# A change to a kernel

A Trainium2 kernel in raw Bass. Each change is traced through the code before it is run; then its result is given, and at the end why.

## The inputs

From the reference program:

~~~python
D_MODEL = 2048
BATCH = 1
SEQ = 512
DEPTH = 2
GRID_W = 64
CTX_LEN = 256
D_MIX = D_MODEL
D_CONV = D_MIX // 4
D_ATTN = D_MIX // 2
D_POOL = D_MIX // 4
N_HEADS = 8
V_DIM = D_ATTN // N_HEADS
QK_DIM = V_DIM // 2
ATTN_SCALE = QK_DIM ** -0.5
Q_BLOCK = 128
CONV_W = 3
POOL_WINDOWS = (2, 4, 8, 16)
N_POOL_GROUPS = 4
POOL_GROUP = D_POOL // N_POOL_GROUPS
ROPE_THETA = 10000.0
LN_EPS = 1e-5
RMS_EPS = 1e-5
DEEPNORM_ALPHA = (2 * DEPTH) ** 0.25
DEEPNORM_BETA = (8 * DEPTH) ** -0.25
SPLIT_SIZES = (D_CONV, D_CONV, D_CONV, D_CONV, D_ATTN, D_ATTN, D_ATTN, D_ATTN, D_POOL, D_POOL)
SPLIT_POINTS = tuple(int(s) for s in np.cumsum(SPLIT_SIZES)[:-1])
D_IN = sum(SPLIT_SIZES)
ATT_K_OFF = 4 * D_CONV + D_ATTN
ATT_V_END = 4 * D_CONV + 3 * D_ATTN
DEPTH_2 = 1
D_MIX_2 = D_MODEL
HEAD_DIM = 64
D_ATTN_2 = D_MIX_2 // 2
D_CONV_2 = D_MIX_2 - D_ATTN_2
N_Q_HEADS = D_ATTN_2 // HEAD_DIM
N_KV_HEADS = 4
GQA_GROUP = N_Q_HEADS // N_KV_HEADS
D_KV = N_KV_HEADS * HEAD_DIM
def setup_inputs(seed=0):
    out = dict(first_inputs(seed))
    for name, value in second_inputs(seed + 1).items():
        if name != "x":
            out[name + "_2"] = value
    return out
def setup_inputs(seed=0):
    import zlib
    import numpy as np
    out = dict(_drawn_inputs(seed))
    spreads = {}
    factors = {'ctx': 4.619,
     'b_mod': 6.473,
     'lam_q1': 8.0,
     'lam_k1': 8.0,
     'lam_q2': 8.0,
     'lam_k2': 8.0,
     'subln_g': 52.34,
     'pool_scale': 58.128,
     'sinks_2': 21.111,
     'rel_bias_2': 3.016}
    for name, (base, spread) in spreads.items():
        noise = np.random.default_rng([zlib.crc32(name.encode()), seed]).standard_normal(out[name].shape)
        drawn = base * np.exp(spread * noise) if base else spread * noise
        out[name] = __import__('jax').numpy.asarray(drawn.astype(out[name].dtype))
    for name, factor in factors.items():
        out[name] = (out[name] * factor).astype(out[name].dtype)
    return out
~~~

## The kernel

This version passes the check below. Parts that the changes do not touch are left out, as marked.

~~~python
import math
from contextlib import ExitStack
import numpy as np
import concourse.bass as bass
from concourse import mybir
F32 = mybir.dt.float32
F32R = mybir.dt.float32r
BF16 = mybir.dt.bfloat16
ALU = mybir.AluOpType
ACT = mybir.ActivationFunctionType
AX_X = mybir.AxisListType.X
P = 128
D = 2048
KT = D // P
SEQ, CTX = 512, 256
# ... lines 16 to 49 left out
TILE0 = {}
_at = 0
for _n, _i, _t in STREAM:
    TILE0[_n] = _at
# ... lines 54 to 72 left out
class At:
    def __init__(self, c, k=0, i=0):
        if isinstance(i, int):
            c, k, i = c + k * i, 0, 0
        self.c, self.k, self.i = c, k, i
    def __add__(self, n):
        return At(self.c + n, self.k, self.i)
    def __sub__(self, n):
        return self + -n
    @property
    def odd(self):
        assert self.k % 2 == 0
        return self.c % 2
    @property
    def half(self):
        assert self.k % 2 == 0
        return At(self.c // 2, self.k // 2, self.i)
    def times(self, n):
        return At(self.c * n, self.k * n, self.i)
    @property
    def val(self):
        return self.i * self.k + self.c if self.k else self.c
def build(nc, A, out):
    with ExitStack() as ctx:
# ... lines 97 to 110 left out
        h_hi = sb("h_hi", KT * SEQ, F32R)
        h_lo = sb("h_lo", KT * SEQ, F32R)
        xy = sb("xy", KT * SEQ)
# ... lines 114 to 141 left out
        S = psum("S", 2048)
        pv = psum("pv", 512)
# ... lines 144 to 164 left out
        whole_glu = (S[:, 2 * SEQ:3 * SEQ], S[:, 3 * SEQ:4 * SEQ])
# ... lines 166 to 224 left out
        hhi_done = sem("hhi_done")
        hlo_done = sem("hlo_done", 2)
# ... lines 227 to 260 left out
        n_ready = sem("n_ready")
# ... lines 262 to 283 left out
        rest_done = sem("rest_done", 2)
# ... lines 285 to 291 left out
        def shown(s, n):
            n = (n if isinstance(n, At) else At(n)) + credits[id(s)]
            assert n.c > 0 or n.k, "a wait for nothing"
            return n.val
# ... lines 296 to 298 left out
        def vec(name, c=0, n=1):
            a = VEC_AT[name]
            return vecs[:, bass.ds(c + a, n)]
# ... lines 302 to 314 left out
        def early_x(k):
            return tile(xy, k, SEQ)
        def tile(t, k, T):
            return t[:, bass.ds(k * SEQ, T)]
        UPPER = KT * CTX
        H_FROM = {"c.h": 0, "c.y": UPPER, "kv1": UPPER}
        def inputs(c, t, k):
            T = CTX if c in H_FROM else SEQ
            return t[:, bass.ds(k * T + H_FROM.get(c, 0), T)]
# ... lines 324 to 328 left out
        def u_padded(is_x):
            T = SEQ if is_x else CTX
            L = T + 2 * PAD
            return xy[:, U_AT[is_x]:U_AT[is_x] + 4 * L].rearrange("p (g l) -> p g l", l=L)
# ... lines 333 to 335 left out
        def part(c, k, T=SEQ):
            return xy[:, bass.ds(k * CTX + KT * CTX, CTX)] if c == "c" else tile(xy, k, T)
        def norm_buffers(c):
            if c == "c":
                return kb[:, 0:CTX], qb[:, 0:CTX], pv, [vtok[:, CTX * n:CTX * (n + 1)] for n in range(4)]
            return t2, t1, misc, [ev[0]] + [work[:, 3072 + SEQ * n:3072 + SEQ * (n + 1)] for n in range(3)]
        def loop(eng, first, last, body):
            with eng.Fori(first, last) as i:
                body(i)
# ... lines 345 to 347 left out
        H_AT = {"c.h": 0, "c.y": 16, "a.h": 32, "a.y": 48, "kv1": 64, "b.h": 80, "b.y": 96, "g.h": 112,
# ... lines 349 to 351 left out
        LN_AT = {"c": 0, "a": 16, "b": 32, "cln": 48, "g": 56}
# ... lines 353 to 357 left out
        CONV0 = {"c": 0, "a": 4, "b": 8, "glu": 12}
# ... lines 359 to 361 left out
        def j_at(phase, i, p=0):
            t = {n: t for n, _, t in STREAM}[phase]
            return At(TILE0[phase] + p, t, i)
        def a_at(phase, i, p=0):
            if phase == "pw":
                return At(TILE0["pw"] - EARLY + p, 4, i)
# ... lines 368 to 372 left out
        def _(sp):
# ... lines 374 to 395 left out
            for e in range(M0_STEPS):
# ... lines 397 to 407 left out
                sp.dma_start(xy[:, s * D:(s + 1) * D], A["wm0"][e:e + 1]).then_inc(m0_landed[s], 16)
# ... lines 409 to 424 left out
            for phase in ("glu", "kv2", "attn2", "pw", "out2"):
# ... lines 426 to 440 left out
        def _(pool):
# ... lines 442 to 524 left out
            def store(c, dst, count):
                pool.wait_ge(x_ready, shown(x_ready, count))
                pool.dma_start(dst, xy3 if c != "c" else xy[:, KT * CTX:].rearrange("p (k t) -> p k t", t=CTX))\
                    .then_inc(x_st, 16)
            grant(pool, rest_done)
# ... lines 530 to 547 left out
            pool.wait_ge(hlo_done, shown(hlo_done, H_AT["c.h"] + KT))
# ... lines 549 to 581 left out
            loop(pool, 0, N_HEADS, kv1_store)
            store("a", x1_d, 32)
            loop(pool, 0, 4, lambda i: mods("bconv", i))
            pool.wait_ge(k_st, shown(k_st, 2 * 16 * N_HEADS))
            pool.wait_ge(v_st, shown(v_st, 2 * 16 * N_HEADS))
            pool.wait_ge(x_st, shown(x_st, 32))
            pool.wait_ge(dve_phase, shown(dve_phase, after("bconv")))
            c_row(2)
            head_step("b")
            pool.wait_ge(dve_phase, shown(dve_phase, after("bhead")))
            pool_weights(1)
# ... lines 593 to 599 stand in the diff
                pool.wait_ge(x_ready, shown(x_ready, 32 + n))
                pool.dma_start(x2_d[:, first:last], xy3[:, first:last]).then_inc(u_place if first == 8 else x_st, 16)
            pool.wait_ge(dve_phase, shown(dve_phase, after("kv2")))
            def biases(i):
                pool.wait_ge(b_used, shown(b_used, At(0, 1, i)))
                pool.sem_inc(pool_step, 1)
                for e in range(2):
                    rows = bass.AP(bias_d.tensor, i * (2 * P * 384) + (e * P * 384 + BLOCK - 1), [[383, P], [1, 256]])
                    pool.dma_start(ev[1][:, 256 * e:256 * e + 256], rows).then_inc(b_ld, 16)
            loop(pool, 0, 8, biases)
            pool.wait_ge(x_st, shown(x_st, 64))
# ... lines 611 to 613 left out
            for h in range(2):
                pool.wait_ge(last_rest_ready, shown(last_rest_ready, h + 1))
                for k in range(8, KT):
                    x = tile(xy, k, SEQ)[:, TOKENS[h]]
                    nc.gpsimd.tensor_tensor(x, x, t1[:, TOKENS[h]], ALU.subtract).then_inc(last_rest_done, 1)
                if h == 0:
                    for k in range(POOL_FIRST, KT):
                        x = tile(xy, k, SEQ)[:, TOKENS[0]]
                        pool.wait_ge(n_ready, shown(n_ready, LN_AT["g"] + k + 1))
                        nc.gpsimd.tensor_scalar(x, x, vec("ln_g2", k), vec("ln_b2", k), ALU.mult, ALU.add)\
                            .then_inc(pool_out, 1)
        @block.scalar
        def _(act):
            def f(out, in_, func=ACT.Copy, **kw):
                return nc.scalar.activation(out, in_, func, **kw)
# ... lines 629 to 643 left out
            def modulate_pair(c, src, T, scale, bias, i, normed=None, to=whole):
                for s in range(2):
                    k = i * 2 + s
                    if normed is not None:
                        act.wait_ge(n_ready, shown(n_ready, At(normed + s + 1, 2, i)))
                    if s == 0 or normed is not None:
                        act.wait_ge(hlo_done, shown(hlo_done, At(H_AT[c] + s - 1, 2, i)))
                        f(to[s][:, 0:T], src(k), ACT.Identity, scale=scale(k), bias=bias(k))
                    f(inputs(c, h_hi, k), src(k), ACT.Identity, scale=scale(k), bias=bias(k)).then_inc(hhi_done, 1)
            def modulate(c, src, T, scale, bias, first=0, last=KT, normed=None, to=whole):
                loop(act, first // 2, last // 2, lambda i: modulate_pair(c, src, T, scale, bias, i, normed, to))
            def split_y(c, T, first=0, last=KT):
                def body(i):
                    for s in range(4):
                        f(tile(h_hi, i * 4 + s, T), part(c, i * 4 + s, T)).then_inc(hhi_done, 1)
                loop(act, first // 4, last // 4, body)
            def half_and_tanh(x, half, th):
                f(half, x, ACT.Copy, scale=0.5)
                return f(th, x, ACT.Tanh, scale=0.5)
# ... lines 663 to 691 left out
            def heads(c):
# ... lines 693 to 695 left out
                def inverse_root(i):
# ... lines 697 to 700 left out
                    f(t2[:, 0:T], misc[:, 0:T], ACT.Ln, scale=1.0 / P, bias=eps[:, 0:1]).then_inc(var_ready, 1)
                    act.drain()
                    f(t2[:, 0:T], t2[:, 0:T], ACT.Exp, scale=-0.5).then_inc(sd_done, 1)
                def exps(i, p):
# ... lines 705 to 707 left out
                    for m in range(2):
                        e = f(maps[m][:, 0:NK], S[:, 1024 * m:1024 * m + NK], ACT.Exp,
                              bias=small[:, m:m + 1], accum_out=small[:, 2 + m:3 + m])
                    e.then_inc(exp_done, 1)
                def projected(i, p):
# ... lines 713 to 721 left out
                    if p == 0:
                        f(ev[0][:, 0:T], x, scale=QK ** -0.5).then_inc(acc_free, 1)
# ... lines 724 to 736 left out
                def squared(i, osq):
                    act.wait_ge(pv_done, shown(pv_done, At(h0, 1, i)))
                    f(osq[:, 0:T], pv[:, 0:T], ACT.Square).then_inc(osq_done, 1)
# ... lines 740 to 843 left out
            def y_high(c, n):
                k = FIRST_OUT[c][n]
                T = TOK[c]
                f(inputs("c.y", h_hi, k) if c == "c" else tile(h_hi, k, T), part(c, k, T)).then_inc(hhi_done, 1)
# ... lines 848 to 875 left out
            def project_out(c, phase, which):
                T = TOK.get(c, SEQ)
                def body(i, split=True):
                    for p in range(4):
# ... lines 880 to 884 left out
                        f(ev[p][:, 0:T], acc[a.odd][:, 0:T], scale=mod(which, 2, i * 4 + p)).then_inc(acc_free, 1)
# ... lines 886 to 922 left out
            def inverse_deviation(c, to=t2):
                act.wait_ge(dev_ready, shown(dev_ready, ST_NO[c] + 1))
                f(t2[:], t2[:], ACT.Ln, bias=eps[:, 0:1])
                act.drain()
                f(to[:], t2[:], ACT.Exp, scale=-0.5).then_inc(ln_sd, 1)
# ... lines 928 to 933 left out
            def deviation(c, T, count):
# ... lines 935 to 937 left out
                f(var[:, 0:T], bank[:, 0:T], ACT.Ln, scale=1.0 / (count * P), bias=eps[:, 0:1])
                act.drain()
                f(var[:, 0:T], var[:, 0:T], ACT.Exp, scale=-0.5).then_inc(ln_sd, 1)
            def norm_affine(c, T, layer, first=0, last=KT):
                def body(i):
                    act.wait_ge(n_ready, shown(n_ready, At(LN_AT[c] + 1, 1, i)))
                    f(part(c, i, T), part(c, i, T), ACT.Identity, scale=vec(f"ln_g{layer}", i),
                      bias=vec(f"ln_b{layer}", i)).then_inc(x_ready, 1)
# ... lines 946 to 948 left out
            f(t1[:, 0:48], vec("c0", 0, 48), ACT.Tanh, scale=0.5).then_inc(setup_act, 1)
# ... lines 950 to 956 left out
            def early_high(q):
# ... lines 958 to 962 left out
                for n in range(4):
                    k = 4 * q + n
                    f(h_hi[:, x_place(n)], x_quarters[q % 2][:, n, :], scale=mod(0, 1, k)).then_inc(e_hi, 1)
                    f(h_hi[:, ctx_place(n)], ctx_tile(k), scale=mod(1, 1, k)).then_inc(e_hi, 1)
# ... lines 967 to 1002 left out
            for c, layer, l in (("c", 0, 0), ("a", 0, 0), ("b", 2, 1)):
                T = TOK[c]
                which = {"c": 1, "a": 0, "b": 2}[c]
                if c == "a":
                    act.wait_ge(x_land, shown(x_land, 8 * KT))
                    hi(At(TILE0["aconv"] + 1))
                    act.wait_ge(tile_done, shown(tile_done, TILE0["aconv"]))
                    act.wait_ge(r_done, shown(r_done, 16))
                    modulate("a.h", late_x, SEQ, *by_set(0), KT // 2, KT)
                if c == "b":
                    hi(At(TILE0["bconv"] + 1))
                    act.wait_ge(tile_done, shown(tile_done, TILE0["bconv"]))
                    modulate("b.h", early_x, SEQ, *by_set(2), KT // 2, KT)
                conv(c)
                heads(c)
                if c == "b":
                    pooling(c)
                    act.wait_ge(tile_done, shown(tile_done, TILE0[c + "out"]))
# ... lines 1021 to 1024 left out
                if c == "a":
                    hi(At(TILE0["kv1"] + 1), (1,))
# ... lines 1027 to 1050 left out
                    inverse_deviation("a")
                    for i in range(1, 5):
                        kv1_norm(i)
                    act.drain()
                    for i in range(5, 7):
                        kv1(i, early=True)
                    kv1(7)
                if c == "b":
                    hi(At(TILE0["glu"] + 1), (1,))
                    log_and_exp()
                    act.wait_ge(rest_ready, shown(rest_ready, 1))
# ... lines 1062 to 1068 stand in the diff
                f(tile(xy, c + 8, SEQ), work[:, 0:SEQ], ACT.Identity, scale=vec("dw", c * TAPS), bias=vec("dw_b", c))
                f(t2[:], work[:, 1:1 + SEQ], scale=vec("dw", c * TAPS + 1)).then_inc(taps_begun, 1)
            def glu(i, first=False):
                if not first:
                    act.wait_ge(x_st, shown(x_st, 64))
                for p in range(6):
                    ch, q = p // 3, p % 3
                    j, a = j_at("glu", i, p), a_at("glu", i, p)
                    hi_next(j, p, first)
                    if q == 0 and (ch or not first):
                        if first:
                            act.wait_ge(u_place, shown(u_place, 16))
                        first_taps(i * 2 + (ch - 1), At(ch, 2, i))
                    elif q < 2:
                        act.wait_ge(conv_done, shown(conv_done, At(CONV0["glu"] + ch, 2, i)))
# ... lines 1084 to 1087 left out
                    if q == 0:
                        f(ev[0][:], x, scale=0.5).then_inc(acc_free, 1)
                    elif q == 1:
                        f(evt[:], x, ACT.Tanh, scale=0.5).then_inc(acc_free, 1)
# ... lines 1092 to 1095 left out
            glu(0, first=True)
            loop(act, 1, 4, glu)
# ... lines 1098 to 1112 left out
            def conv_silu(i):
                us = [tile(xy, i * 2 + (6 + s), SEQ) for s in range(2)]
                for s in range(2):
                    act.wait_ge(n_ready, shown(n_ready, At(LN_AT["cln"] + s - 1, 2, i)))
                    act.wait_ge(u2_ready, shown(u2_ready, At(s - 3, 2, i)))
                    f(us[s], us[s], ACT.Identity, scale=vec("cln_g", i * 2 + (s - 2)), bias=vec("cln_b", i * 2 + (s - 2)))
# ... lines 1119 to 1126 left out
            def pw_input(k):
                act.wait_ge(half_done, shown(half_done, j_at("attn2", 7, 1) + 1))
                f(tile(h_hi, 8 + k, SEQ), tile(xy, 8 + k, SEQ)).then_inc(hhi_done, 1)
            def attn2(i, proj=True, attn=True, silu=False, gate=True):
                for p in range(2):
# ... lines 1132 to 1134 left out
                    if not attn and p == 0:
                        value_columns(1)
                        act.wait_ge(conv_done, shown(conv_done, CONV0["glu"] + 8))
# ... lines 1138 to 1141 left out
                    if attn and p == 0:
                        for e in range(2):
                            act.wait_ge(m2_ready, shown(m2_ready, At(e - 1, 2, i)))
                            o = 8 + 12 * e
                            for b in range(4):
                                s = s2[e][:, 256 * b + (P if b == 0 else 0):256 * (b + 1)]
                                f(s, s, ACT.Exp, bias=small[:, o + b:o + b + 1],
                                  accum_out=small[:, o + 4 + b:o + 5 + b])
                            f(small[:, o + 8:o + 12], small[:, o:o + 4], ACT.Exp,
                              bias=sink[:, bass.ds(i * 2 + (e - 2), 1)]).then_inc(e2_done, 1)
# ... lines 1152 to 1160 left out
                    if proj and p == 0:
                        act.wait_ge(tile_done, shown(tile_done, j + 1))
                        f(qb[:], acc[a.odd][:, :], scale=QK ** -0.5).then_inc(acc_free, 1)
# ... lines 1164 to 1174 left out
            def pw(i):
                for t in range(2):
                    j = j_at("pw", i, t)
                    hi(j + 1)
                    for s in range(2):
# ... lines 1180 to 1187 left out
                        f(ev[s][:], acc[a.odd][:, :], ACT.Identity,
                          bias=vec("b_pw", i * 4 + m)).then_inc(acc_free, 1)
                for s in range(4):
                    f(tile(h_hi, i * 4 + s, SEQ), tile(xy, i * 4 + s, SEQ)).then_inc(hhi_done, 1)
            loop(act, 0, 2, pw)
            act.wait_ge(dve_phase, shown(dve_phase, after("pw")))
            act.wait_ge(tile_done, shown(tile_done, TILE0["out2"]))
            split_y("g", SEQ, KT // 2, KT)
            project_out("g", "out2", 4)
            hi(At(TILE0["out2"] + KT - 1))
            for k in (6, 7):
                act.wait_ge(old_ready, shown(old_ready, 8 * ST_NO["g"] + k + 1))
                act.wait_ge(ssq_added, shown(ssq_added, 16 * ST_NO["g"] + k + 3))
                f(ev[(k + 6) % 4][:], tile(xy, k, SEQ), ACT.Square).then_inc(ssq_ready, 1)
            def new_square(h, m):
# ... lines 1203 to 1205 left out
                f(ev[n % 4][:, TOKENS[h]], tile(xy, 14 + m, SEQ)[:, TOKENS[h]], ACT.Square).then_inc(ssq_ready, 1)
            def last_inverse(h):
# ... lines 1208 to 1210 left out
                f(t2[:, TOKENS[h]], t2[:, TOKENS[h]], ACT.Ln, bias=eps[:, 0:1])
                act.drain()
                f(last_dev[h], t2[:, TOKENS[h]], ACT.Exp, scale=-0.5).then_inc(ln_sd, 1)
            def last_affine(h, first, last):
                for k in range(first, last):
                    x = tile(xy, k, SEQ)[:, TOKENS[h]]
                    act.wait_ge(n_ready, shown(n_ready, LN_AT["g"] + KT * h + k + 1))
                    f(x, x, ACT.Identity, scale=vec("ln_g2", k), bias=vec("ln_b2", k)).then_inc(x_ready, 1)
# ... lines 1219 to 1227 left out
        def _(pe):
            mm = nc.tensor.matmul
            def product(o, j, ks, w_k0=0, split_before=None, beside=None, at=0, beside_n=3, stride=None):
                for n, k in enumerate(ks):
# ... lines 1232 to 1235 left out
                    if split_before is not None:
                        pe.wait_ge(hlo_done, shown(hlo_done, split_before + k + 1))
# ... lines 1238 to 1240 left out
                    mm(o, w_hi[:, w], h_hi[:, x], start=n == 0, stop=False)
                    mm(o, w_hi[:, w], h_lo[:, x], start=False, stop=False)
                    last = mm(o, w_lo[:, w], h_hi[:, x], start=False, stop=n == len(ks) - 1)
# ... lines 1244 to 1251 left out
            def pair_block(o, j, h, t, k, at=0):
# ... lines 1253 to 1255 left out
                if t == 0:
                    pe.wait_ge(hlo_done, shown(hlo_done, h + k + 1))
                w = slice(jt.odd * D + k * P, jt.odd * D + (k + 1) * P)
                x = slice(k * T + at, (k + 1) * T + at)
                mm(o[t], w_hi[:, w], h_hi[:, x], start=k == 0, stop=False)
                mm(o[t], w_hi[:, w], h_lo[:, x], start=False, stop=False)
                last = mm(o[t], w_lo[:, w], h_hi[:, x], start=False, stop=k == KT - 1)
# ... lines 1263 to 1266 left out
            def first_context_tiles():
                o = (acc[0][:, 0:CTX], acc[1][:, 0:CTX])
                pe.wait_ge(u_evac, shown(u_evac, 2))
                for t in range(2):
                    for k in range(KT):
                        pair_block(o, j_at("cconv", 0, 0), H_AT["c.h"], t, k)
            def early_block(q, t, n, of_x):
# ... lines 1274 to 1284 left out
                mm(o, w_hi[:, w], h_hi[:, x], start=begins, stop=False, skip_group_check=not of_x)
                mm(o, w_hi[:, w], h_lo[:, x], start=False, stop=False, skip_group_check=not of_x)
                last = mm(o, w_lo[:, w], h_hi[:, x], start=False, stop=ends, skip_group_check=not of_x)
# ... lines 1288 to 1308 left out
            def mod0_step(e, slot):
# ... lines 1310 to 1314 left out
                for q in range(4):
                    k = 4 * part_k + q
                    last = mm(to[32 * q:32 * (q + 1), :], csil0[:, 32 * k:32 * (k + 1)],
                              xy[:, slot * D + MC * q:slot * D + MC * (q + 1)], start=part_k == 0, stop=part_k == 3)
# ... lines 1319 to 1338 left out
            def conv(c):
                phase = c + "conv"
                def body(g, ctx_norm=None, first=False):
                    if first and c != "c":
                        first_pair(j_at(phase, g, 0), a_at(phase, g, 0), TOK[c], H_AT[c + ".h"],
# ... lines 1344 to 1502 left out
            def project_out(c, phase, last_head=None):
                T = TOK.get(c, SEQ)
                def first_tile():
# ... lines 1506 to 1509 left out
                    for n, k in enumerate(FIRST_OUT[c]):
# ... lines 1511 to 1514 left out
                        pe.wait_ge(hlo_done, shown(hlo_done, H_AT[c + ".y"] + n + 1))
# ... lines 1516 to 1570 left out
            def mean(c, T):
                pe.wait_ge(rsum_ready, shown(rsum_ready, LN_NO[c] + 1))
                mm(pv[:, 0:T], ones[:], t1[:, 0:T], start=True, stop=True).then_inc(mean_done, 1)
# ... lines 1574 to 1626 left out
            def glu(i, first=False):
# ... lines 1628 to 1630 left out
                    weight_tile(j_at("glu", i, p), a_at("glu", i, p), SEQ, h2)
# ... lines 1632 to 1718 left out
        def _(dve):
            tt, ts, stt = nc.vector.tensor_tensor, nc.vector.tensor_scalar, nc.vector.scalar_tensor_tensor
# ... lines 1721 to 1726 left out
            def lo(j, halves=(0, 1)):
                for h in halves:
                    dve.wait_ge(hi_done, shown(hi_done, j.times(2) + (h + 1)))
                    s = slice(j.odd * D + h * D // 2, j.odd * D + (h + 1) * D // 2)
                    tt(w_lo[:, s], raw[:, s], w_hi[:, s].bitcast(F32), ALU.subtract).then_inc(lo_done, 1)
# ... lines 1732 to 1736 left out
            def modulated(c, T, i, to=whole):
                for s in range(2):
                    dve.wait_ge(hhi_done, shown(hhi_done, At(H_AT[c] + s + 1, 2, i)))
                    tt(inputs(c, h_lo, i * 2 + s), to[s][:, 0:T], inputs(c, h_hi, i * 2 + s).bitcast(F32),
                       ALU.subtract).then_inc(hlo_done, 1)
# ... lines 1742 to 1747 left out
            def modulate(c, src, T, scale, bias, first=0, last=KT):
                loop(dve, first // 2, last // 2, lambda i: modulate_pair(c, src, T, scale, bias, i))
            def split_y(c, T, first=0, last=KT):
                loop(dve, first // 4, last // 4, lambda i: split_four(c, T, i))
            def split_four(c, T, i):
                for s in range(4):
                    k = i * 4 + s
                    dve.wait_ge(hhi_done, shown(hhi_done, At(H_AT[c] + s + 1, 4, i)))
                    tt(tile(h_lo, k, T), part(c[0], k, T), tile(h_hi, k, T).bitcast(F32),
                       ALU.subtract).then_inc(hlo_done, 1)
# ... lines 1758 to 1861 left out
            def heads(c, l):
# ... lines 1863 to 1868 left out
                def head_norm(i):
# ... lines 1870 to 1873 left out
                    stt(y, t2[:, 0:T], vec(f"subln{l}"), y, ALU.mult, ALU.mult).then_inc(y_done, 1)
# ... lines 1875 to 1936 left out
                def step(i, proj=True, attn=True, norm=True):
                    for p in range(4):
# ... lines 1939 to 1947 left out
                        if proj and p == 3:
# ... lines 1949 to 1959 left out
                            tt(k_lo[:, SEQ:NK], k_raw, k_hi[:, SEQ:NK].bitcast(F32), ALU.subtract)
# ... lines 1961 to 1967 left out
                            for _, y, hi, low in qk:
                                last = tt(low[:, 0:SEQ], y[:], hi[:, 0:SEQ].bitcast(F32), ALU.subtract)
# ... lines 1970 to 1978 left out
                    elif c == "a":
# ... lines 1980 to 1984 left out
                        lo(j_at("aout", 0, 1))
# ... lines 1986 to 2004 left out
                if phase == "bhead":
                    one_plus((4,))
                    up, shift = modc[:, 48 * 4 + 16:48 * 4 + 32], modc[:, 48 * 4:48 * 4 + 16]
                    tt(vec("c0", 0, KT), vec("ln_g1", 0, KT), up, ALU.mult)
                    tt(vec("c1", 0, KT), vec("ln_b1", 0, KT), up, ALU.mult)
                    dve.drain()
                    tt(vec("c1", 0, KT), vec("c1", 0, KT), shift, ALU.add)
# ... lines 2012 to 2024 left out
            def early_pool(n):
                if n:
# ... lines 2027 to 2030 left out
                    ts(to, early_mix[:, 0:T], vec("pool_s0", g), None, ALU.mult).then_inc(y_pre, 1)
# ... lines 2032 to 2046 left out
            def y_low(c, n):
                k, T = FIRST_OUT[c][n], TOK[c]
                high, low = (inputs("c.y", t, k) if c == "c" else tile(t, k, T) for t in (h_hi, h_lo))
                dve.wait_ge(hhi_done, shown(hhi_done, H_AT[c + ".y"] + n + 1))
                tt(low, part(c, k, T), high.bitcast(F32), ALU.subtract).then_inc(hlo_done, 1)
            def box_means(box, d, T, g):
# ... lines 2053 to 2065 left out
                stt(d, s[:, o:o + T], 1.0 / w, u, ALU.mult, ALU.subtract)
# ... lines 2067 to 2069 left out
                for at, e in ((0, 0), (T - 8, 8)):
                    tt(d[:, at:at + 8], cut[:, e:e + 8], u[:, at:at + 8], ALU.subtract)
# ... lines 2072 to 2079 left out
            def pool_product(c, l, g):
                T = TOK[c]
                dve.wait_ge(box_mm, shown(box_mm, 4 * PASS[c] + g + 1))
                stt(part(c, 12 + g, T), pv[:, 0:T], vec(f"pool_s{l}", g), t2[:, 0:T],
                    ALU.mult, ALU.mult).then_inc(pool_done, 1)
            def pooling(c, l):
                T, phase = TOK[c], c + "pool"
                box_edges(c)
                for g, w in enumerate(WINDOWS):
                    box_difference(c, g)
                    lo(j_at(phase, 0, g + 5))
# ... lines 2091 to 2097 left out
            def project_out(c, phase, alpha, which=None):
# ... lines 2099 to 2101 left out
                def body(i, split=True):
                    for p in range(4):
                        if split or p:
                            lo(j_at(phase, i, p) + 1)
# ... lines 2106 to 2122 left out
                def shifted(i, tiles=range(4)):
                    for p in tiles:
                        j, a, k = j_at(phase, i, p), a_at(phase, i, p), 4 * (i - 2) + p
                        if phase != "out2" or 4 * i + p < KT - 1:
                            lo(j + 1)
# ... lines 2128 to 2131 left out
                        if k == 0:
                            dve.wait_ge(mean_done, shown(mean_done, LN_NO[c] + 1))
                            ts(t2[:], pv[:, :], 2.0 / D, None, ALU.mult)
# ... lines 2135 to 2138 left out
                        tt(old, old, t2[:], ALU.subtract).then_inc(old_ready, 1)
                        dve.wait_ge(xin_land[p % 2], shown(xin_land[p % 2], (R_AT[c] // 2 + 2 * i + p // 2 + 1) * 16))
                        stt(x, x, alpha, t2[:], ALU.mult, ALU.subtract)
# ... lines 2142 to 2144 left out
                        if phase == "bout" and k == 7:
                            lo(j + 2, (0,))
                        if phase == "aout" and k == 7:
                            dve.wait_ge(x_land, shown(x_land, 8 * KT + 16))
                            lo(j + 2, (0,))
# ... lines 2150 to 2155 left out
                def last_tiles():
                    lo(j_at(phase, 3, 3))
                    for k in (6, 7):
                        old, x = part(c, k), (qb, kb)[k % 2][:, 0:SEQ]
                        tt(old, old, t2[:], ALU.subtract).then_inc(old_ready, 1)
                        dve.wait_ge(xin_land[k % 2], shown(xin_land[k % 2], (R_AT[c] // 2 + 8) * 16))
                        stt(x, x, alpha, t2[:], ALU.mult, ALU.subtract)
# ... lines 2163 to 2178 left out
                    def variance(h):
                        cols = TOKENS[h]
                        dve.wait_ge(stat_done, shown(stat_done, 2 * ST_NO[c] + 2 * h + 1))
                        ts(t1[:, cols], last_sums[h][0], 1.0 / D, None, ALU.mult)
# ... lines 2183 to 2187 left out
                        stt(t2[:, cols], last_sums[h][1], 1.0 / D, t2[:, cols], ALU.mult, ALU.subtract)\
# ... lines 2189 to 2192 left out
                    def scaled_part(h, first, last):
                        dve.wait_ge(ln_sd, shown(ln_sd, LN_NO[c] + h + 1))
                        dve.drain()
                        for k in range(first, last):
# ... lines 2197 to 2199 left out
                            tt(x, x, last_dev[h], ALU.mult).then_inc(n_ready, 1)
# ... lines 2201 to 2211 left out
                    for k in range(DVE_LAST, KT):
                        x = part(c, k)[:, TOKENS[1]]
                        ts(x, x, vec("ln_g2", k), vec("ln_b2", k), ALU.mult, ALU.add).then_inc(dve_out, 1)
# ... lines 2215 to 2219 left out
                else:
# ... lines 2221 to 2226 left out
                    dve.sem_inc(rsum_ready, 1)
                    shifted(2)
                    if c == "g":
                        shifted(3, range(2))
                        last_tiles()
                        return
                    shifted(3)
                    dve.drain()
                    dve.sem_inc(dsum_ready, 1)
                    if c == "a":
                        lo(At(TILE0["kv1"] + 1), (1,))
# ... lines 2238 to 2243 stand in the diff
                ts(t1[:], stats[0], 1.0 / D, None, ALU.mult)
                dve.drain()
                tt(t2[:], t1[:], t1[:], ALU.mult)
                dve.drain()
                dve.wait_ge(stat_done, shown(stat_done, 2 * ST_NO[c] + 2))
                stt(t2[:], stats[1], 1.0 / D, t2[:], ALU.mult, ALU.subtract).then_inc(dev_ready, 1)
            def less_rest(k, n):
                for m in range(n):
                    x = tile(xy, k + m, SEQ)
                    tt(x, x, t1[:], ALU.subtract)
            def scaled(k, n, dev=t2):
                for m in range(n):
                    x = tile(xy, k + m, SEQ)
                    tt(x, x, dev[:], ALU.mult).then_inc(n_ready, 1)
            def less_mean(c, T, count):
                mean = norm_buffers(c)[0]
                dve.wait_ge(mean_done, shown(mean_done, LN_NO[c] + 1))
                ts(mean[:, 0:T], pv[:, 0:T], 1.0 / (count * P), None, ALU.mult)
                dve.drain()
            def centre(c, T, g, base=0):
                for n in range(4):
                    x = part(c, base + g * 4 + n, T)
                    tt(x, x, norm_buffers(c)[0][:, 0:T], ALU.subtract).then_inc(d_ready, 1)
# ... lines 2267 to 2272 left out
            def normalise(c, T, base, count, i=0):
                var = norm_buffers(c)[1]
                dve.wait_ge(ln_sd, shown(ln_sd, LN_NO[c] + 1))
                def scale(i, N):
                    for n in range(N):
                        x = part(c, i * N + (base + n), T)
                        tt(x, x, var[:, 0:T], ALU.mult).then_inc(n_ready, 1)
                if count <= 4:
                    scale(i, count)
                else:
                    loop(dve, 0, count // 4, lambda i: scale(i, 4))
# ... lines 2284 to 2286 left out
            grant(dve, lo_done, hlo_done, sq_added, ssq_added, mod_used, conv_done, qk_ready, gate_used, y_done, r_done, b_used,
# ... lines 2288 to 2290 left out
            stt(t2[:, 0:48], t1[:, 0:48], 1.0, vec("c0", 0, 48), ALU.add, ALU.mult)
            dve.drain()
            ts(csil[:], t2[:, 0:48], 0.5, None, ALU.mult)
            ts(csil0.rearrange("p (k n) -> p n k", n=32)[:, 0:2, :],
# ... lines 2295 to 2297 left out
            def mod0_add(g):
# ... lines 2299 to 2304 left out
                for w in range(2):
                    to = modc[:, 48 * w + 16 * what + 4 * Q:48 * w + 16 * what + 4 * (Q + 1)]
                    stt(to, part_sums.rearrange("p (s w) -> p w s", w=2)[:, w, :], float(what),
                        vec("b_mod0", 16 * what + 4 * Q, 4), ALU.add, ALU.add)
                dve.drain()
                dve.sem_inc(m0_mod, 1)
            def early_low(q):
                x_place, ctx_place = early_place(q)
                for n in range(4):
                    k = 4 * q + n
                    for m, (to, x) in enumerate(((x_place(n), x_quarters[q % 2][:, n, :]), (ctx_place(n), ctx_tile(k)))):
                        dve.wait_ge(e_hi, shown(e_hi, 8 * q + 2 * n + m + 1))
                        last = stt(h_lo[:, to], x, mod(m, 1, k), h_hi[:, to].bitcast(F32), ALU.mult, ALU.subtract)
# ... lines 2318 to 2328 left out
            for l in range(DEPTH):
                tt(lam[:, l:l + 1], small[:, 5 + 2 * l:6 + 2 * l], small[:, 4 + 2 * l:5 + 2 * l], ALU.subtract)
                s = vec(f"subln{l}")
                ts(s, s, 1.0 - LAM_INIT[l], None, ALU.mult)
            dve.drain()
            for l in range(DEPTH):
                ts(lam[:, l:l + 1], lam[:, l:l + 1], -LAM_INIT[l], None, ALU.add)
            for name in ("cln_g", "cln_b"):
                s = vec(name, 0, 8)
                ts(s, s, 0.5, None, ALU.mult)
            dve.wait_ge(setup_pe, shown(setup_pe, 1))
            tt(bias_row[:], bias_row[:], S[0:16, 3 * SEQ:3 * SEQ + 384], ALU.add).then_inc(setup_dve, 1)
            lo(At(0))
# ... lines 2342 to 2345 left out
            lo(At(1))
            early_low(1)
            mod0_add(2)
            lo(At(2))
            early_low(2)
            mod0_add(3)
            lo(At(3))
# ... lines 2353 to 2355 left out
            lo(j_at("cconv", 0, 0))
# ... lines 2357 to 2363 left out
            lo(j_at("cconv", 0, 1))
# ... lines 2365 to 2368 left out
            for c, l in (("c", 0), ("a", 0), ("b", 1)):
                T = TOK[c]
                if c == "a":
                    dve.wait_ge(x_land, shown(x_land, 8 * KT))
                    lo(At(TILE0["aconv"] + 1))
                    modulate("a.h", late_x, SEQ, *by_set(0), KT // 2, KT)
                    less_mean("c", CTX, KT)
                    nc.vector.memset(norm_buffers("c")[1], 0.0)
                if c == "b":
                    lo(At(TILE0["bconv"] + 1))
                    modulate("b.h", early_x, SEQ, *by_set(2), KT // 2, KT)
# ... lines 2380 to 2388 left out
                if c == "a":
# ... lines 2390 to 2396 left out
                    def kv1_norm(i):
                        lo(j_at("kv1", i, 0) + 1)
                        less_rest(i * 4 - 4, 4)
                        lo(j_at("kv1", i, 1) + 1)
# ... lines 2401 to 2403 left out
                        scaled(i * 4 - 4, 4)
# ... lines 2405 to 2407 left out
                    loop(dve, 2, 5, kv1_norm)
                    dve.wait_ge(x_ready, shown(x_ready, 32))
                    for i in range(5, 7):
                        kv1(i, early=True)
                    kv1(7)
                    phase_done("kv1")
                if c == "b":
                    dve.wait_ge(stat_done, shown(stat_done, 2 * ST_NO["b"] + 1))
                    ts(t1[:], stats[0], 1.0 / D, None, ALU.mult)
                    dve.drain()
                    dve.sem_inc(rest_ready, 1)
# ... lines 2419 to 2437 stand in the diff
            nc.vector.memset(t1[:], 0.0)
            dve.drain()
            TAP_PARTS = (range(2, 10), range(10, 20), range(20, TAPS))
            def taps(c, part, begun, between=None):
                u = tile(xy, c + 8, SEQ)
                if part == 0:
                    dve.wait_ge(taps_begun, shown(taps_begun, begun))
                for tap in TAP_PARTS[part]:
                    if between is not None and tap == 26:
                        between()
                    w = vec("dw", c * TAPS + tap)
# ... lines 2449 to 2459 left out
            def glu(i, first=False):
                for ch in range(2):
                    for q in range(3):
                        lo_next(j_at("glu", i, 3 * ch + q), 3 * ch + q, first)
                        if ch or not first:
                            taps(i * 2 + (ch - 1), q, At(ch, 2, i))
                    dve.wait_ge(acc_free, shown(acc_free, a_at("glu", i, 3 * ch + 1) + 1))
                    stt(work[:, TAPS - 1:TAPS - 1 + SEQ], evt[:], 1.0, ev[0][:], ALU.add, ALU.mult).then_inc(conv_done, 1)
                    dve.drain()
                    dve.wait_ge(acc_free, shown(acc_free, a_at("glu", i, 3 * ch + 2) + 1))
                    stt(gates[:, bass.ds(i * 1024 + 512 * ch, SEQ)], ev[3][:], 1.0, ev[2][:],
                        ALU.add, ALU.mult).then_inc(gs_done, 1)
            glu(0, first=True)
            loop(dve, 1, 4, glu)
            for p in range(3):
                lo(j_at("kv2", 0, p) + 1)
                taps(7, p, 8, between=lambda: lo(j_at("kv2", 0, 3) + 1))
# ... lines 2477 to 2488 left out
            def conv_silu(i):
                for s in range(2):
                    dve.wait_ge(th_done, shown(th_done, At(s - 1, 2, i)))
                    u = tile(xy, i * 2 + (6 + s), SEQ)
                    stt(u, ev[2 * s][:], 1.0, u, ALU.add, ALU.mult).then_inc(u2_ready, 1)
            def gate2(i):
                dve.wait_ge(acc_free, shown(acc_free, a_at("attn2", i, 1) + 1))
                stt(tile(xy, i, SEQ), evt[:], 1.0, ev[3][:], ALU.add, ALU.mult).then_inc(gate_used, 1)
            def attn2(i, proj=True, attn=True, silu=False, gate=True):
                B = ev[1][:, :].rearrange("p (e k) -> p e k", e=2)
                for p in range(2):
                    if proj:
                        lo(j_at("attn2", i, p) + 1)
                    if not attn and p == 0:
                        cln_squares()
                    if attn and p == 0:
                        dve.wait_ge(b_ld, shown(b_ld, At(0, 32, i)))
                        dve.wait_ge(pv2_done, shown(pv2_done, At(-1, 1, i)))
                        for e in range(2):
# ... lines 2508 to 2520 left out
                            ts(small[:, o:o + 4], small[:, o:o + 4], sink[:, bass.ds(i * 2 + (e - 2), 1)], -1.0,
                               ALU.max, ALU.mult).then_inc(m2_ready, 1)
                        for e in range(2):
# ... lines 2524 to 2530 left out
                            for b in range(4):
                                s = s2[e][:, 256 * b + (P if b == 0 else 0):256 * (b + 1)]
                                last = ts(s, s, small[:, o + 4 + b:o + 5 + b], None, ALU.mult)
# ... lines 2534 to 2540 left out
                if not proj:
                    for k in range(8):
                        dve.wait_ge(hhi_done, shown(hhi_done, H_AT["pw"] + k + 1))
                        tt(tile(h_lo, 8 + k, SEQ), tile(xy, 8 + k, SEQ), tile(h_hi, 8 + k, SEQ).bitcast(F32),
                           ALU.subtract).then_inc(hlo_done, 1)
                    gate2(i - 1)
                    dve.drain()
                if attn:
                    dve.wait_ge(pv2_done, shown(pv2_done, At(0, 1, i)))
                    y = tile(xy, i - 1, SEQ)
                    tt(y, pv[:, :], y, ALU.mult).then_inc(y2_done, 1)
# ... lines 2552 to 2557 left out
            def pw(i):
                for t in range(2):
                    lo(j_at("pw", i, t) + 1)
                    for s in range(2):
                        m = 2 * t + s
                        dve.wait_ge(acc_free, shown(acc_free, a_at("pw", i, m) + 1))
                        tt(tile(xy, i * 4 + (8 + m), SEQ), ev[s][:], gates[:, bass.ds(i * 2048 + 512 * m, SEQ)],
# ... lines 2565 to 2581 left out
def edge_table():
    T = 64
    out = np.zeros((4, 16), np.float32)
    for g, w in enumerate(WINDOWS):
        for e in range(16):
            t = e if e < 8 else T - 16 + e
            lo, hi = max(t - w // 2, 0), min(t + w - w // 2, T)
            out[g, e] = np.float32(1) / np.float32(hi - lo)
# ... lines 2590 to 2601 left out
def kernel(x, c, ctx, c_ctx, w_mod, b_mod, w_in, conv_w, lam_q1, lam_k1, lam_q2, lam_k2, subln_g,
# ... lines 2603 to 2639 left out
    vec = {"b_mod0": cols(b_mod[0]), "b_mod1": cols(b_mod[1]), "b_mod2": cols(b_ada_2),
# ... lines 2641 to 2647 left out
           "c0": cols(c), "c1": cols(c_ctx), "c2": cols(c_2)}
# ... lines 2649 to 2651 left out
    arrays = {
# ... lines 2653 to 2660 left out
        "vecs": np.concatenate([vec[n] for n, _ in VECS], axis=1),
# ... lines 2662 to 2676 left out
~~~

## The check

Each version is built for the chip and then run in the instruction-level simulator with its race detector on. The run must end, and the outputs must be finite and agree with the reference within bounds. A version can fail by a data race, a semaphore race, a deadlock, NaN or inf, wrong values, a read of memory that it has not written, or a refusal by the build. The simulator fills memory that was never written with NaN and refuses most reads of bytes that still belong to an earlier tile.

## Change 1, to the kernel above

~~~diff
--- before.py
+++ after.py
@@ -593,7 +593,7 @@
             pool.wait_ge(dve_phase, shown(dve_phase, after("bpool")))
             residual("b", "bout", x1_d)
             pool.wait_ge(rest_ready, shown(rest_ready, 1))
-            for k in range(4, KT):
+            for k in range(2, KT):
                 x = tile(xy, k, SEQ)
                 nc.gpsimd.tensor_tensor(x, x, t1[:], ALU.subtract).then_inc(rest_done, 1)
             for first, last, n in ((8, 12, 4), (12, KT, 8), (0, 8, KT)):
@@ -1062,7 +1062,10 @@
                     f(t2[:], t1[:], ACT.Square).then_inc(mean_sq, 1)
                     inverse_deviation("b", pv)
             act.wait_ge(tile_done, shown(tile_done, TILE0["glu"]))
-            modulate("g.h", lambda i: tile(xy, i, SEQ), SEQ, lambda k: vec("c0", k), lambda k: vec("c1", k),
+            for k in range(2):
+                act.wait_ge(n_ready, shown(n_ready, LN_AT["b"] + k + 1))
+                f(inputs("g.h", h_hi, k), tile(xy, k, SEQ), ACT.Identity, scale=vec("c0", k), bias=vec("c1", k)).then_inc(hhi_done, 1)
+            modulate("g.h", lambda i: tile(xy, i, SEQ), SEQ, lambda k: vec("c0", k), lambda k: vec("c1", k), first=2,
                      normed=LN_AT["b"], to=whole_glu)
             def first_taps(c, done):
                 act.wait_ge(conv_done, shown(conv_done, done + CONV0["glu"]))
@@ -2238,6 +2241,8 @@
                     add_square(15)
                     dve.drain()
                     dve.sem_inc(ssum_ready, 1)
+                    if c == "b":
+                        lo(At(TILE0["glu"] + 1), (1,))
                 phase_done(phase)
             def finish_stats(c):
                 dve.wait_ge(stat_done, shown(stat_done, 2 * ST_NO[c] + 1))
@@ -2419,19 +2424,29 @@
                     dve.wait_ge(stat_done, shown(stat_done, 2 * ST_NO["b"] + 2))
                     dve.wait_ge(mean_sq, shown(mean_sq, 1))
                     stt(t2[:], stats[1], 1.0 / D, t2[:], ALU.mult, ALU.subtract).then_inc(dev_ready, 1)
-                    for k in range(4):
+                    for k in range(2):
                         x = tile(xy, k, SEQ)
                         stt(x, stats[0], -1.0 / D, x, ALU.mult, ALU.add)
             dve.wait_ge(ln_sd, shown(ln_sd, LN_NO["b"] + 1))
             dve.drain()
-            scaled(0, 2, pv)
+            def first_low(k):
+                dve.wait_ge(hhi_done, shown(hhi_done, H_AT["g.h"] + k + 1))
+                tt(inputs("g.h", h_lo, k), whole_glu[k], inputs("g.h", h_hi, k).bitcast(F32), ALU.subtract).then_inc(hlo_done, 1)
+            for k in range(2):
+                scaled(k, 1, pv)
+                if k:
+                    first_low(0)
+                dve.drain()
+                ts(whole_glu[k], tile(xy, k, SEQ), vec("c0", k), vec("c1", k), ALU.mult, ALU.add)
+            dve.wait_ge(rest_done, shown(rest_done, 2))
+            scaled(2, 2, pv)
+            dve.drain()
+            first_low(1)
             def next_pair(i):
-                dve.wait_ge(rest_done, shown(rest_done, At(-2, 2, i)))
+                dve.wait_ge(rest_done, shown(rest_done, At(0, 2, i)))
                 scaled(i * 2, 2, pv)
                 modulated("g.h", SEQ, i - 1, whole_glu)
-            loop(dve, 1, 4, next_pair)
-            lo(At(TILE0["glu"] + 1), (1,))
-            loop(dve, 4, KT // 2, next_pair)
+            loop(dve, 2, KT // 2, next_pair)
             modulated("g.h", SEQ, KT // 2 - 1, whole_glu)
             dve.drain()
             nc.vector.memset(work[:, 0:TAPS - 1], 0.0)
~~~

### Trace

1. Hunks in order.
- Pool: mean subtraction covers k = 2..15 instead of 4..15, so `rest_done` gets 14 increments instead of 12. Touches xy and t1.
- ACT: tiles 0 and 1 of "g.h" get only `h_hi`, straight from xy. `modulate` starts at `first=2`.
- DVE `project_out`: `lo(At(TILE0["glu"] + 1), (1,))` is added for c == "b" after `ssum_ready`.
- DVE: its own mean subtraction shrinks to k = 0, 1. `first_low` is new, and DVE now writes `whole_glu[0]` and `whole_glu[1]` in PSUM (S columns 1024..1535 and 1536..2047). `rest_done` indices shift, the loop runs 2..7, and the old `lo` leaves.

2. Pool counts. k=2,3 give 1 and 2; k=4,5 give 3 and 4; k=14,15 give 13 and 14. DVE waits `shown(rest_done, 2)` before `scaled(2, 2, pv)`. `next_pair(2)` waits At(0,2,2)=4 for tiles 4,5; i=4 waits 8 for tiles 8,9; i=7 waits 14 for tiles 14,15. Credits are added by `shown` on every wait, so the two granted ones do not shift the match.

3. Can Pool touch tiles 2 and 3 too early? It waits `rest_ready` 1, raised after `stat_done`, the write of t1 and `dve.drain()`. DVE no longer writes those tiles before `scaled(2, 2, pv)`, and the `range(2)` loop covers exactly 0 and 1. Each tile loses the mean once.

4. ACT counts. H_AT["g.h"]=112 and LN_AT["b"]=32. Tile 0 waits `n_ready` 33 and raises `hhi_done` to 113; tile 1 waits 34 and raises it to 114. `modulate` becomes `loop(act, 1, 8)`. At i=1, s=0 it waits `n_ready` 35 and `hlo_done` 113; at s=1, 36 and 114. At i=4 the waits are 41/42 and 119/120; at i=7, 47/48 and 125/126. DVE raises `n_ready` to 33, 34, then 35, 36 by `scaled(2, 2, pv)`. `first_low(0)` and `first_low(1)` make `hlo_done` 113 and 114, and `next_pair(2)` calls `modulated(..., 1)`, whose waits are 115 and 116. All counts agree.

5. Is there a cycle? `first_low(0)` needs `hhi_done` 113, which needs `n_ready` 33 and `tile_done` of the finished tiles. `first_low(1)` needs 114, which needs `n_ready` 34. ACT's i=1 needs 35, raised before `first_low(1)`, and 113. At i=1, s=1 it needs 114 of `hlo_done`, and DVE reaches that with no further ACT result than `hhi_done` 114. The chain runs to its end.

6. The moved `lo`. It waits for `hi_done` of glu+1, half 1. ACT issues `hi(At(TILE0["glu"] + 1), (1,))` under `if c == "b"`, before its wait on `rest_ready`. DVE has already raised `ssum_ready`, so the statistics need nothing after the `lo`. Half 0 came from `lo(j + 2, (0,))` at k == 7, so the order of `lo_done` increments is kept. The internals of `hi` are left out. No printed line makes that ACT `hi` depend on a later DVE result.

7. Legality. `ts(whole_glu[k], tile(xy, k, SEQ), vec("c0", k), vec("c1", k), ...)` writes 512 fp32, one bank, from SBUF with two fp32 [P,1] scalars; VectorE may write 4-byte elements to PSUM. `first_low` has one PSUM input. A rounding difference against ACT's fused form is absorbed, since low = whole − high. c0 and c1 were written by DVE in "bhead".

8. Bank sharing with ACT. ACT writes bank S2 at i=1, s=0 only after `hlo_done` 113 and `n_ready` 35. DVE may then be in `first_low(1)` on bank S3. ACT writes S3 only after 114. Earlier PE use of S precedes the `stat_done` matmuls, and matmuls complete in program order. Where `stats` lies is left out; DVE's own reads of it are drained before these writes. No collision here.

9. Same-engine order on DVE, unrolled:
- k=0: `scaled(0,1,pv)`; `dve.drain()`; `ts(whole_glu[0], ...)`.
- k=1: `scaled(1,1,pv)`; wait `hhi_done` 113; `first_low(0)` reads `whole_glu[0]`; `dve.drain()`; `ts(whole_glu[1], ...)`.
- Then: wait `rest_done`; `scaled(2,2,pv)`; `dve.drain()`; `first_low(1)`.
Is the write of `whole_glu[0]` ordered with its read in `first_low(0)`? The first drain precedes the `ts` and the second follows the read. The `ts` carries no `then_inc`.

10. Could the `hhi_done` 113 wait order it indirectly? ACT raises 113 after `n_ready` 33, which comes from `scaled(0,1,pv)`, issued before the `ts`. ACT's activation reads xy and never `whole_glu[0]`, so 113 can arrive before the `ts` completes. Waiting for 114 would pass through the completion of `scaled(1)`, but `first_low(0)` asks only for 113. The wait does not close it.

11. Does the one instruction between them, `scaled(1,1,pv)`, close it? The Trainium skill's VectorE page says the pipeline DRAIN does not make a same-engine read-after-write safe, and measured that a semaphore or one intervening DVE op removes the stale read. So silicon would probably give right values. A race detector that works by ordering edges sees neither a semaphore nor a drain here. The kernel's own lines match that stricter view: the `lam` writes have further operations behind them and still get `dve.drain()`, and so does the write to `work` in `glu`, ahead of `stt(gates...)`. Tile 1's path has its drain; tile 0's has none.

12. Remaining reads. `ts(whole_glu[k], ...)` reads xy[k] after a drain in both trips. `first_low(1)` is drained. `h_lo` tile 0 is written after `hhi_done` 113, behind ACT's `tile_done` wait, so PE has finished with the old contents.

13. Weighing. Counts, banks, legality and progress all hold. The one open place is the unordered write and read of `whole_glu[0]` on VectorE, present on every schedule. The forecast is a data race report there. The doubt left is whether the detector accepts an intervening operation as order.

Verdict before the run: it fails with a data race (chance of passing: 32 in 100).

### Result

The version failed with a data race.

~~~text
RaceCondition: Single-core race (core 0)
READ(S) without proper synchronization with prior op WRITE(S) which is DVE instruction #2342, but this READ is only synchronized with DVE instructions through #2341.
Prior Instruction I-22515 : DVE TensorScalarPtr out=[dt.float32@S_set+1024:[[2048, 128], [1, 512]]] in=[dt.float32@xy_set:[[8192, 128], [1, 512]], dt.float32@vecs_set+554:[[602, 128], [1, 1]], dt.float32@vecs_set+570:[[602, 128], [1, 1]]] op0=AluOpType.mult reverse0=False op1=AluOpType.add reverse1=False apply_transpose=False is_tensor_scalar_addr=False is_scalar_tensor_tensor=False is_tensor_tensor_scan=False negate_second_output=False 
Current Instruction I-22518 : DVE TensorTensor wait:S[hhi_done]>=113 out=[dt.float32r@h_lo_set:[[8192, 128], [1, 512]]] in=[dt.float32@S_set+1024:[[2048, 128], [1, 512]], dt.float32@h_hi_set:[[8192, 128], [1, 512]]] op=AluOpType.subtract  update:S[hlo_done]++1
~~~

## Trying a fix

Steps 9 to 11 found it: I-22515 is the `ts` into `whole_glu[0]` (S column 1024), DVE instruction #2342. I-22518 is `first_low(0)`, synchronized only through #2341. A drain must stand between them; moving the loop's second `dve.drain()` ahead of `first_low(0)` also keeps `scaled(1, 1, pv)` ordered before its `ts`.

~~~diff
--- before.py
+++ after.py
@@ -2435,7 +2435,7 @@
             for k in range(2):
                 scaled(k, 1, pv)
+                dve.drain()
                 if k:
                     first_low(0)
-                dve.drain()
                 ts(whole_glu[k], tile(xy, k, SEQ), vec("c0", k), vec("c1", k), ALU.mult, ALU.add)
             dve.wait_ge(rest_done, shown(rest_done, 2))
~~~

In the second trip the drain now completes both the write of `whole_glu[0]` and `scaled(1, 1, pv)` before their readers. `first_low(0)` and the next `ts` use different banks, and `first_low(1)` keeps its drain. Every semaphore count stays, and ACT still needs only `n_ready` 33 for `hhi_done` 113, so no cycle arises. The remaining risk is a hidden fault over earlier users of S or in the moved `lo`, whose neighbours are partly left out. Chance of passing: 86 in 100.

The patched version passed the check.

The pass confirms that the moved drain ends the race and that no second fault was hidden behind it in the simulator; the patched version was not run on a chip. It cures the fault with no added drain. Two words are too strong: "A drain must stand" (a semaphore would serve), and "needs only `n_ready` 33" (ACT also waits `tile_done`).

## Why change 1 failed

The message gives the rule: a same-engine read needs synchronization that covers the prior write.

Before the change ACT wrote the whole value and then `h_hi` with `.then_inc(hhi_done, 1)`, so the `hhi_done` wait in `modulated` covered both writes.

On a chip, `scaled(1, 1, pv)` lies between write and read. The Trainium skill's VectorE page reports that one intervening DVE op removed the stale read in its measured cases. So likely only the checker objects; this pair on a chip is not run.

The trace in hindsight. The forecast was right. Steps 9 and 10 decided it, and both hold. Recounted, the waits of step 4 hold, as do the 14 increments of `rest_done` in step 2. Step 6 leaned on the left-out body of `hi`, and step 8 on the unseen place of `stats`; the patched version keeps those lines and passes, which supports both in the simulator. The result settles the doubt in steps 11 and 13: the checker does not take an intervening VectorE operation as order.

To carry over. When a change moves a producer onto the same VectorE queue as its reader, find, between the write and the read, a drain or a wait that is passed only after the producer, or a later compute operation of its engine, has completed. A drain before the write, a wait raised by another engine's unrelated work, or one operation in between does not satisfy the race detector.
